# A change to a kernel

A Trainium2 kernel in raw Bass. Each change is traced through the code before it is run; then its result is given, and at the end why.

## The inputs

From the reference program:

~~~python
D_MODEL = 1024
BATCH = 1
SEQ = 512
DEPTH = 2
GRID_W = 64
CTX_LEN = 256
N_MIXERS = 2
N_SSD_LAYERS = (DEPTH + N_MIXERS - 1) // N_MIXERS
N_ATTN_LAYERS = DEPTH // N_MIXERS
EPS = 1e-6
SSD_EXPAND = 2
D_INNER = SSD_EXPAND * D_MODEL
SSD_HEADDIM = 64
SSD_HEADS = D_INNER // SSD_HEADDIM
SSD_GROUPS = 8
SSD_HPG = SSD_HEADS // SSD_GROUPS
D_STATE = 128
CONV_W = 5
SSD_CHUNK = 128
CONV_DIM = D_INNER + 2 * SSD_GROUPS * D_STATE
SSD_IN_DIM = 2 * D_INNER + 2 * SSD_GROUPS * D_STATE + 2 * SSD_HEADS
HEAD_DIM = 64
N_Q_HEADS = D_MODEL // HEAD_DIM
N_KV_HEADS = 4
Q_PER_KV = N_Q_HEADS // N_KV_HEADS
D_ATTN = N_Q_HEADS * HEAD_DIM
QKV_DIM = (N_Q_HEADS + 2 * N_KV_HEADS) * HEAD_DIM
ROPE_AXIS_DIM = HEAD_DIM // 2
ROPE_THETA = 10000.0
Q_BLOCK = 128
N_EXPERTS = 16
D_EXPERT = D_MODEL
EC_CAPACITY = 2
DEPTH_2 = 1
CHUNK = 64
N_MEM = 256
BRANCH_WIDTH = 512
N_BRANCH = 3
LRU_WIDTH = BRANCH_WIDTH
LRU_BLOCKS = 8
LRU_BLOCK = LRU_WIDTH // LRU_BLOCKS
CONV_WIDTH = 4
LRU_C = 8.0
def setup_inputs(seed=0):
    out = dict(first_inputs(seed))
    for name, value in second_inputs(seed + 1).items():
        if name != "x":
            out[name + "_2"] = value
    return out
def setup_inputs(seed=0):
    import zlib
    import numpy as np
    out = dict(_drawn_inputs(seed))
    spreads = {}
    factors = {'attn_q_norm_w': 8.0,
     'attn_k_norm_w': 8.0,
     'lru_b_a_2': 22.642,
     'lru_b_x_2': 8.0,
     'pool_scale_2': 4.909,
     'b_gate_2': 8.0,
     'g_mix_post_2': 3.454,
     'g_mem_pre_2': 4.44,
     'g_mem_kv_2': 2.959,
     'g_mem_post_2': 13.894,
     'g_ffn_pre_2': 11.422,
     'g_ffn_post_2': 22.021}
    for name, (base, spread) in spreads.items():
        noise = np.random.default_rng([zlib.crc32(name.encode()), seed]).standard_normal(out[name].shape)
        drawn = base * np.exp(spread * noise) if base else spread * noise
        out[name] = __import__('jax').numpy.asarray(drawn.astype(out[name].dtype))
    for name, factor in factors.items():
        out[name] = (out[name] * factor).astype(out[name].dtype)
    return out
~~~

## The kernel

This version passes the check below. Parts that the changes do not touch are left out, as marked.

~~~python
import itertools
from contextlib import ExitStack
import numpy as np
import concourse.bass as bass
from concourse import mybir
F32 = mybir.dt.float32
F32R = mybir.dt.float32r
BF16 = mybir.dt.bfloat16
ALU = mybir.AluOpType
ACT = mybir.ActivationFunctionType
AX = mybir.AxisListType
P = 128
D = 1024
KD = D // P
LAT, CTX = 512, 256
# ... lines 16 to 19 left out
HALF = 512
DI = 2048
H = 32
HD = 64
# ... lines 24 to 30 left out
E = 16
NEG = -3.0e38
QH, KVH = 16, 4
# ... lines 34 to 48 left out
class Ring:
    def __init__(self, env, plan):
# ... lines 51 to 57 left out
        self.ends = []
        self.hi, self.lo = env.hi, env.lo
        self.low_p, self.high_s = env.cut_sems
        self.act, self.highs = env.nc.scalar, 0
        self.ahead = self.done_ahead = 0
        self.limit = len(plan)
    def view(self, k, a, b):
        return self.slots[:, k % SLOTS, 0:a * b].rearrange("p (a b) -> p a b", a=a)
    def take(self, marks):
        first, before = len(self.ends), self.marks
        for m in marks:
            self.marks += m
            self.ends.append([(self.done, self.marks)])
        return first, before
    def take_cut(self, chunks):
        before, blocks_before, out = self.marks, self.blocks_p, []
# ... lines 74 to 85 left out
    def cut_high(self, eng, blocks, views, m):
        k, ks, cols, _ = blocks[m]
        if m == 0 or blocks[m - 1][0] != k:
            self.wait(eng, k)
        if m >= CUTS:
            eng.wait_ge(self.done, blocks[m - CUTS][3])
        src, hi = views[k][:, ks, cols], self.part(self.hi, m, ks, cols)
        if eng is self.act:
            return eng.activation(hi, src, ACT.Copy)
        return eng.tensor_copy(hi, src)
    def cut_low(self, pool, blocks, views, m):
        k, ks, cols, _ = blocks[m]
        hi, lo = self.part(self.hi, m, ks, cols), self.part(self.lo, m, ks, cols)
        pool.tensor_tensor(lo, views[k][:, ks, cols], hi, ALU.subtract).then_inc(self.low_p, 1)
    def cut(self, pool, blocks, views):
        for m in range(len(blocks)):
            self.cut_high(pool, blocks, views, m)
# ... lines 103 to 111 stand in the diff
            pool.tensor_copy(self.part(self.hi, m, ks, cols), src[:, ks, cols])
            pool.drain()
            self.cut_low(pool, [(k, ks, cols, 0)] * (m + 1), {k: src}, m)
        self.ahead = len(blocks)
    def cut_after(self, act, blocks, views, m, marks):
        while m < len(blocks) and (m < CUTS or blocks[m - CUTS][3] <= marks):
            self.cut_high(act, blocks, views, m).then_inc(self.high_s, 1)
            m += 1
        return m
    def cut_rest(self, pool, blocks, views):
        for m in range(self.done_ahead, len(blocks)):
            self.highs += 1
            pool.wait_ge(self.high_s, self.highs)
            self.cut_low(pool, blocks, views, m)
    def part(self, x, m, ks, cols):
        a, b = ks.stop - ks.start, cols.stop - cols.start
        return x[:, m % CUTS, 0:a * b].rearrange("p (a b) -> p a b", a=a)
    def load_to(self, sp, end):
        while self.loaded < min(end, self.limit):
            k = self.loaded
            if k >= SLOTS:
                for sem, count in self.ends[k - SLOTS]:
                    sp.wait_ge(sem, count)
            src = self.plan[k]
            sp.dma_start(self.view(k, src.shape[1], src.shape[2]), src).then_inc(self.landed[k % SLOTS], 16)
            self.loaded += 1
    def wait(self, pe, k):
        pe.wait_ge(self.landed[k % SLOTS], 16 * (k // SLOTS + 1))
class Stream:
# ... lines 141 to 143 left out
    def view(self, n):
        return self.slots[n % len(self.slots)].rearrange("p (k n) -> p k n", k=4)
    def load_to(self, sp, end):
        for n in range(self.loaded, min(end, CHUNKS * E)):
# ... lines 148 to 152 left out
            if n == CHUNKS * E - 1 and self.pieces:
                for i, landed in enumerate(self.pieces):
                    ks = slice(0, 2) if i == 0 else slice(i + 1, i + 2)
                    sp.dma_start(self.view(n)[:, ks, :], src[:, ks, :]).then_inc(landed, 16)
                self.loaded = n + 1
                continue
            sp.dma_start(self.view(n), src).then_inc(self.landed[n % len(self.slots)], 16)
            self.loaded = n + 1
    def wait(self, eng, n):
        eng.wait_ge(self.landed[n % len(self.slots)], 16 * (n // len(self.slots) + 1))
class Stage:
    def __init__(self, env, base):
        self.env = env
        self.at = base
# ... lines 167 to 179 left out
        self.at = -(-self.at // 8) * 8
        self.at += int(np.prod(shape[1:]))
        return carve_r(self.env, f"{name}_{self.env.stage}", self.at - int(np.prod(shape[1:])), shape, dtype)
    def sem(self, name):
        num = self.bank[self.n]
        self.n += 1
        return self.es.enter_context(self.env.nc.semaphore(f"{name}_{self.env.stage}", num))
# ... lines 187 to 190 left out
        def _(pool):
            pool.sem_clear(range(other[0], other[-1] + 1))
# ... lines 193 to 195 left out
def carve(env, at, shape):
    size = int(np.prod(shape[1:]))
    assert at + size <= AREA
    v = env.area[0:shape[0], at:at + size]
    if len(shape) == 3:
        v = v.rearrange("p (a b) -> p a b", a=shape[1])
    elif len(shape) == 4:
        v = v.rearrange("p (a b c) -> p a b c", a=shape[1], b=shape[2])
    return v
def carve_r(env, name, at, shape, dtype=F32R):
    size = int(np.prod(shape[1:]))
    assert at + size <= AREA and at % 8 == 0, (name, at, size)
    env.tiles += 1
    return env.nc.alloc_sbuf_tensor_at(f"{name}_{env.tiles}", shape, dtype, offset=env.area_at + 4 * at)[:]
# ... lines 210 to 222 left out
    for _ in range(n):
# ... lines 224 to 234 left out
        at = 0
# ... lines 236 to 244 left out
        block = st.block()
        ps = env.ps
        @block.sync
        def _(sp):
            env.ring_.load_to(sp, 1)
            for i, s in enumerate(env.xin):
                sp.dma_start(env.x0[:, i, :], s).then_inc(env.x0_in, 16)
            env.ring_.load_to(sp, SLOTS)
# ... lines 253 to 278 left out
        def _(pe):
            pe.wait_ge(masks, 2)
            pe.wait_ge(loaded, 16 * (len(pieces) + 1))
            for t in range(tiles):
                pe.transpose(ps[:, t, 0:P], rows[:, t, :], env.ident[:]).then_inc(turned, 1)
            keep_busy(pe, env, 7, 3)
        @block.vector
        def _(dve):
            for t in range(tiles):
                dve.wait_ge(turned, t + 1)
                dve.tensor_copy(env.cols[:, t * P:(t + 1) * P], ps[:, t, 0:P]).then_inc(copied, 1)
        @block.scalar
        def _(act):
            act.wait_ge(masks, 1)
            for src, t, r, k in pieces:
                act.dma_start(rows[r:r + k, t, :], src).then_inc(loaded, 16)
            act.dma_start(env.dtb[:], ins["ssd_dt_bias"].rearrange("a b c -> a (b c)")
                          .partition_broadcast(P)).then_inc(loaded, 16)
            act.wait_ge(loaded, 16 * (len(pieces) + 1))
            act.wait_ge(copied, 1)
            for v in range(2):
                act.activation(env.cond[:, :, v], env.cols[:, 8 * v:8 * v + 8], ACT.Silu)
def col(env, name, i=0):
    a = env.col_at[name] + i
    return env.cols[:, a:a + 1]
class Modulate:
    def __init__(self, env, st, chunks, banks, keep=()):
        self.env, self.chunks, self.banks, self.keep = env, chunks, banks, keep
        self.n = len(chunks)
        self.cond, self.pick = st.sb("padded_conditions", [P, KD, 32]), st.sb("pick_rows", [P, 2])
        self.part = st.sb("partial_rows", [P, HALF])
# ... lines 310 to 313 left out
        self.m0 = env.mods
# ... lines 315 to 318 left out
    def place(self, i):
# ... lines 320 to 333 left out
    def products(self, pe, i, k):
        env, bank = self.env, self.banks[0]
# ... lines 336 to 339 left out
        env.ring_.wait(pe, k)
# ... lines 341 to 346 left out
    def copy(self, act, i):
        act.wait_ge(self.env.mod_used, self.m0 + i + 1)
# ... lines 349 to 369 left out
        env, (layer, c) = self.env, self.chunks[i]
# ... lines 371 to 381 left out
    def store(self, sp):
        for i, (layer, c) in enumerate(self.chunks):
            if c // 2 in self.keep:
                sp.wait_ge(self.added, i + 1)
                sp.dma_start(self.env.mod_dram[layer, :, c * HALF:(c + 1) * HALF], self.rows[:, self.place(i)]).then_inc(self.stored, 16)
    def kept(self, sp):
        sp.wait_ge(self.stored, 16 * sum(c // 2 in self.keep for _, c in self.chunks))
class ModulateFours:
    def __init__(self, env, st, chunks, banks, keep=()):
        self.env, self.chunks, self.banks, self.keep = env, chunks, banks, keep
# ... lines 392 to 394 left out
        self.part = st.sb("partial_rows", [P, 4, HALF])
# ... lines 396 to 399 left out
        self.m0 = env.mods
# ... lines 401 to 404 left out
    def place(self, i):
# ... lines 406 to 421 left out
    def products(self, pe, i, k):
        env, bank = self.env, self.banks[0]
# ... lines 424 to 460 left out
        env = self.env
# ... lines 462 to 482 left out
def prologue(env, base, hT):
    ps, ring = env.ps, env.ring_
# ... lines 485 to 487 left out
    with Stage(env, base) as st:
        mod = Modulate(env, st, [(0, c) for c in (0, 2, 1, 3)], (4, 5))
        whole = st.sb("features", [P, 4, HALF])
# ... lines 491 to 493 left out
        scaled, turned, out, high, low = (st.sem("rows_scaled"), st.sem("turned"), st.sem("features_out"), st.sem("high_parts"),
                                          st.sem("low_parts"))
        at = [mod.end(i) for i in range(mod.n)]
        block = st.block()
        @block.sync
        def _(sp):
            mod.start(sp)
            ring.load_to(sp, len(ring.ends) + SLOTS)
        @block.gpsimd
        def _(pool):
            mod.prepare(pool)
            for n, (o, m, u, k) in enumerate(groups):
                pool.wait_ge(out, n + 1)
                pool.tensor_copy(hh[:, k, o:o + m], whole[:, n % 4, 0:m]).then_inc(high, 1)
# ... lines 508 to 583 left out
def products(pe, out, x, y, start, stop):
    if not isinstance(x, tuple):
        return pe.matmul(out, x, y, start=start, stop=stop)
    for n, (a, b) in enumerate(((x[0], y[0]), (x[0], y[1]), (x[1], y[0]))):
        mm = pe.matmul(out, a, b, start=start and n == 0, stop=stop and n == 2)
    return mm
def norm_turn(env, base, src, hT, groups, width=D, token_out=None, load=None, keep=None, ssd=False, ahead=(), first=None, tiled=False):
    parts = isinstance(hT, tuple)
    ps, ring = env.ps, env.ring_
    nt = sum(g[1] for g in groups)
    kd = width // P
    with Stage(env, base) as st:
# ... lines 596 to 608 left out
        whole = st.sb("features", [P, 2, HALF]) if parts else None
        kept = st.sem("copy_kept")
        parted, inverse, high = st.sem("parts_made"), st.sem("rstd_ready"), st.sem("high_parts")
# ... lines 612 to 616 left out
        block = st.block()
# ... lines 618 to 636 left out
        def _(pool):
            if ssd:
                pool.wait_ge(d_in, 16)
                for i in range(nt):
                    pool.wait_ge(xt_in[i % 2], 16 * (i // 2 + 1))
                    v = xb[:, i % 2, :].rearrange("p (h e) -> p h e", e=HD)
                    pool.tensor_tensor(v, v, dsk.unsqueeze(2).broadcast_to([P, H, HD]), ALU.mult).then_inc(dx, 1)
            if ahead:
                if tiled:
                    pool.wait_ge(scaled, nt)
                ring.cut_ahead(pool, ahead)
# ... lines 648 to 786 left out
def ssd_project(env, t, base):
    ps, ring, ins = env.ps, env.ring_, env.ins
    nz, nx = DI // HALF, (DI + 2 * G * NS) // HALF
    ft = nx * 4
    with Stage(env, base) as st:
# ... lines 792 to 811 left out
        first, at = len(ring.ends), []
        parts = [[(all_k, slice(0, 2 * H), 2)]] + [marked(HALF)] * nz + [[(all_k, slice(f * P, (f + 1) * P), 2) for f in range(4)]] * nx
        m0, b0, blocks = ring.marks, ring.blocks_p, []
# ... lines 815 to 819 left out
        views = {k: ring.view(k, KD, 2 * H if n == 0 else HALF) for n, k in enumerate(sorted({b[0] for b in blocks}))}
# ... lines 821 to 824 left out
        block = st.block()
# ... lines 826 to 929 left out
        def _(pool):
            mod.prepare(pool)
            ring.cut(pool, blocks, views)
# ... lines 933 to 1019 left out
    ps = env.ps
# ... lines 1021 to 1068 left out
        block = st.block()
# ... lines 1070 to 1313 left out
def project_add(env, base, X, hT, kd, gate=None, norm=None, load=None, out=None, ahead=None):
    ps, ring = env.ps, env.ring_
# ... lines 1316 to 1324 left out
        cuts, m0, b0 = ring.take_cut([[(slice(k, k + 2), slice(0, HALF), NL if c == nk - 1 and k + 2 == ks else 1)
                                       for k in range(0, ks, 2)] for _ in range(2) for c, ks in enumerate(sizes)])
        views = {cuts[0][0] + n: ring.view(cuts[0][0] + n, sizes[n % nk], HALF) for n in range(2 * nk)}
# ... lines 1328 to 1330 left out
        block = st.block()
        @block.gpsimd
        def _(pool):
            ring.cut_rest(pool, cuts, views)
# ... lines 1335 to 1348 left out
        def _(pe):
            for m, (_, ks, cols, _) in enumerate(cuts):
                n, q = m // pairs, m % pairs
                pe.wait_ge(ring.low_p, b0 + m + 1)
                hi, lo = (ring.part(x, m, ks, cols) for x in (ring.hi, ring.lo))
                for j in range(NL):
                    for k in (2 * q, 2 * q + 1):
                        mm = products(pe, ps[:, 4 * n + j, :], tuple(x[:, k, j * P:(j + 1) * P] for x in hT),
                                      (hi[:, k % 2, :], lo[:, k % 2, :]), k == 0, k == kd - 1)
                    if q == pairs - 1 or j == NL - 1:
                        mm.then_inc(ring.done, 1)
# ... lines 1360 to 1418 left out
def project_add_turn(env, base, X, hT, kd, norm, parts, gain, ahead, keep=None, memory=None):
    ps, ring = env.ps, env.ring_
    with Stage(env, base) as st:
# ... lines 1422 to 1424 left out
        ss, ms = st.sb("mean_squares", [P, 3, NL]), st.sb("row_mean_squares", [P, NL])
# ... lines 1426 to 1428 left out
        scaled, turned, high, parted = st.sem("rows_scaled"), st.sem("turned"), st.sem("high_parts"), st.sem("parts_made")
# ... lines 1430 to 1437 left out
        cuts, m0, b0 = ring.take_cut(chunks)
        views = {cuts[0][0] + n: ring.view(cuts[0][0] + n, kd if n < 2 else KD, HALF) for n in range(len(chunks))}
# ... lines 1440 to 1442 left out
        block = st.block()
        @block.gpsimd
        def _(pool):
            ring.cut_rest(pool, cuts, views)
            ring.cut_ahead(pool, ahead, cuts)
        @block.sync
        def _(sp):
            sp.dma_start(spread, norm.partition_broadcast(P)).then_inc(row_in, 16)
            ring.load_to(sp, len(ring.ends) + SLOTS)
            if keep is not None:
                sp.wait_ge(summed, NL)
                sp.dma_start(keep.rearrange("t p d -> p t d"), X[:, 0:NL, :]).then_inc(kept, 16)
                sp.wait_ge(kept, 16)
# ... lines 1456 to 1575 left out
        def _(dve):
# ... lines 1577 to 1600 left out
            def lows(ks):
# ... lines 1602 to 1630 left out
def gate_out(env, base, y, rstd, parts, X, gates, load):
    ps, ring = env.ps, env.ring_
# ... lines 1633 to 1635 left out
    with Stage(env, base) as st:
# ... lines 1637 to 1640 left out
        eps_in, turned, high, low = st.sem("eps_in"), st.sem("banks_turned"), st.sem("high_parts"), st.sem("low_parts")
        rows_in, x_in, out = st.sem("rows_in"), st.sem("x_in"), st.sem("products_out")
        cuts, m0, b0 = ring.take_cut([[(slice(k, k + 2), slice(0, HALF), NT if c == 1 and k == KD - 2 else 1)
                                       for k in range(0, KD, 2)] for _ in range(2) for c in range(2)])
        views = {cuts[0][0] + n: ring.view(cuts[0][0] + n, KD, HALF) for n in range(4)}
# ... lines 1646 to 1648 left out
        block = st.block()
# ... lines 1650 to 1714 left out
        def _(act):
            def cut(m):
                k, ks, cols, _ = cuts[m]
                if m == 0 or cuts[m - 1][0] != k:
                    ring.wait(act, k)
                if m >= CUTS:
                    act.wait_ge(ring.done, cuts[m - CUTS][3])
                hi = ring.part(ring.hi, m, ks, cols)
                for q in range(2):
                    mm = act.activation(hi[:, q, :], views[k][:, ks.start + q, :], ACT.Copy, scale=gain(m, q))
                mm.then_inc(ring.high_s, 1)
# ... lines 1726 to 1740 left out
        def _(dve):
            def lows(p):
# ... lines 1743 to 1784 left out
def dispatch(env, layer, X, nt, start, rest, top, first_rows):
    ps = env.ps
# ... lines 1787 to 1790 left out
    with Stage(env, nt * D) as st:
# ... lines 1792 to 1819 left out
        block = st.block()
        parts = [(0, 6, 0, NL)] + ([(1, 0, 0, NC)] if nt > NL else [])
        @block.sync
        def _(sp):
            sp.dma_start(rw, env.ins["moe_router_w"][layer].rearrange("(k p) e -> p k e", p=P)).then_inc(w_in, 16)
            if nt > NL:
                sp.dma_start(env.sum_dram[layer][0:nt * P, :].rearrange("(t p) d -> p t d", p=P), X[:, 0:nt, :]).then_inc(kept, 16)
            start(sp)
            sp.wait_ge(stored, 16 * nt)
            rest(sp)
            if nt > NL:
                sp.wait_ge(kept, 16)
        @block.gpsimd
        def _(pool):
            pool.memset(rws, 0.0).then_inc(padded, 1)
            pool.memset(aff, -1.0).then_inc(cleared, 1)
            pool.wait_ge(stored, 16 * nt)
            if nt > NL:
                pool.wait_ge(kept, 16)
            pool.wait_ge(listed, 1)
            lists, n = env.picks if nt > NL else env.spots, first_rows.shape[0]
            pool.indirect_dma_start(out=first_rows, out_offset=None, in_=env.xn_dram[layer],
                                    in_offset=bass.IndirectOffsetOnAxis(ap=lists[0:n, 0:1], axis=0)).then_inc(env.gathered[0], 16)
# ... lines 1843 to 1913 left out
        def _(dve):
# ... lines 1915 to 1993 left out
            first, second = ((by_half[:, a:a + E], by_half[:, a + 64:a + 64 + E]) for a in (0, 32))
# ... lines 1995 to 1999 left out
            place = token if nt > NL else env.tokens[:]
# ... lines 2001 to 2018 left out
def experts_columns(env, layer, X, nt, stream):
    ps, ring = env.ps, env.ring_
    L, R = PICK
    ctx = nt > NL
    segs = [(0, L)] + ([(L, R)] if ctx else [])
    S = sum(m for _, m in segs)
    with Stage(env, 0) as st:
# ... lines 2026 to 2030 left out
        if ctx:
            sc, gc = st.sb("context_silu", [2 * R, HALF]), st.sb("context_gate", [2 * R, HALF])
            hTc = st.sb("context_hidden_turned", [P, 4, 2 * R])
            yc = [st.sb(f"context_rows{i}", [2 * R, HALF]) for i in range(2)]
# ... lines 2035 to 2045 left out
        block = st.block()
# ... lines 2047 to 2227 left out
def experts_combined(env, layer, X, stream, hidden, gain, follow, base):
    ps, ring = env.ps, env.ring_
    L = PICK[0]
    with Stage(env, NL * D) as st:
# ... lines 2232 to 2248 left out
        flipped, high, parted = st.sem("rows_turned"), st.sem("high_parts"), st.sem("parts_made")
        st.at = base
        part = follow(st, parted)
        block = st.block()
# ... lines 2253 to 2276 left out
        def _(pool):
            pool.iota(tokens_, pattern=[[1, LAT]], base=0, channel_multiplier=0,
                      allow_small_or_imprecise_dtypes=True).then_inc(numbered, 1)
            for p in range(1, E // 2):
                pool.wait_ge(turned, p)
                where = bass.IndirectOffsetOnAxis(ap=env.spots[:, p:p + 1], axis=0)
                pool.indirect_dma_start(out=rows_in, out_offset=None, in_=env.xn_dram[layer],
                                        in_offset=where).then_inc(gathered[0], 16)
            pool.wait_ge(read, 2 * E)
            part.cut_early(pool)
            part.gpsimd(pool)
        @block.tensor
        def _(pe):
# ... lines 2290 to 2320 left out
            for e in range(E):
# ... lines 2322 to 2339 left out
                for c in range(2):
                    last = (e, c) == (E - 1, 1)
                    if not last:
                        stream.wait(pe, CHUNKS * e + 4 + c)
# ... lines 2344 to 2362 left out
        def _(act):
# ... lines 2364 to 2393 left out
            for k in range(KD):
                act.wait_ge(flipped, k + 1)
                act.activation(hidden[0][:, k, :], ps[:, k, :], ACT.Copy, scale=gain(k)).then_inc(high, 1)
            part.scalar(act)
        @block.vector
        def _(dve):
# ... lines 2400 to 2443 left out
            for k in range(KD):
                dve.wait_ge(high, k + 1)
                dve.scalar_tensor_tensor(hidden[1][:, k, :], ps[:, k, :], gain(k), hidden[0][:, k, :], ALU.mult,
                                         ALU.subtract).then_inc(parted, 1)
            part.vector(dve)
def expert_stream(env, layer):
    area = [carve(env, AREA - (i + 1) * SLOT, [P, SLOT]) for i in range(6)]
    ring = [env.ring[:, (env.moe_at[layer] + c) % SLOTS, :] for c in range(SLOTS)]
# ... lines 2452 to 2461 left out
    at, rows = (KD * PICKS, PICKS) if nt > NL else (NL * D + KD * P, P)
# ... lines 2463 to 2468 left out
def project(env, base, jobs, mix=None):
    with Stage(env, base) as st:
        part = project_in(env, st, jobs, mix)
        block = st.block()
# ... lines 2473 to 2477 left out
def project_in(env, st, jobs, mix=None, parted=None, cut_first=0):
    ps, ring = env.ps, env.ring_
    part = Env()
    part.first = len(ring.ends)
    left = st.sem("sums_copied")
    closes = lambda kd, ks: ks.stop == kd
    cuts, m0, b0 = ring.take_cut([[(ks, cols, len(groups) if closes(kd, ks) else 1) for ks, cols, groups in blocks]
                                  for kd, _, blocks in jobs])
    views = {cuts[0][0] + c: ring.view(cuts[0][0] + c, kd, width) for c, (kd, width, _) in enumerate(jobs)}
# ... lines 2487 to 2507 left out
    def gpsimd(pool):
        for m in range(done_ahead, len(cuts)):
            ring.highs += 1
            pool.wait_ge(ring.high_s, ring.highs)
# ... lines 2512 to 2516 left out
        at = env.col_at["lru_a_param_2"]
# ... lines 2518 to 2553 left out
    def tensor(pe):
        g = m = 0
        for kd, _, blocks in jobs:
            for ks, cols, groups in blocks:
                pe.wait_ge(ring.low_p, b0 + m + 1)
# ... lines 2559 to 2573 left out
    def scalar(act):
        g, marks = 0, m0
        if cut_first:
            ring.wait(act, cuts[cut_first][0])
# ... lines 2578 to 2581 left out
        for kd, _, blocks in jobs:
# ... lines 2583 to 2593 left out
    part.sync, part.gpsimd, part.vector, part.tensor, part.scalar = sync, gpsimd, vector, tensor, scalar
    part.cut_early = cut_early
    return part
ALL_K = slice(0, KD)
def features(h, cols, tok, copies):
    return ALL_K, cols, [(lambda k, w: (w, tuple(x[:, k, tok] for x in h)), cols.stop - cols.start, tok.stop - tok.start, copies)]
def tokens(h, cols, tiles):
    groups = [((lambda k, w, t=t: (tuple(x[:, k, t * P:(t + 1) * P] for x in h), w)), P, cols.stop - cols.start, copies)
              for t, copies in tiles]
    step = min(KD, CUT // (cols.stop - cols.start))
    return [(slice(k, k + step), cols, groups) for k in range(0, KD, step)]
def tile(f):
# ... lines 2606 to 2612 stand in the diff
        prob, pT = st.sb("probabilities", [P, 2, 2, LAT]), st.sb("probabilities_turned", [P, 2, 2, LAT])
        spread = st.sb("inverses_spread", [P, 2, 2 * P])
        stat = st.sb("row_stats", [P, 4, 4, 2])
# ... lines 2616 to 2618 left out
        block = st.block()
        tiles = lambda n: n % NL + 1
        keys = lambda n: tiles(n) * P
        both = lambda n: ps[:, 2 * (n % 2):2 * (n % 2) + 2, 0:keys(n)]
        rows = [slice(r * HD, (r + 1) * HD) for r in range(2)]
# ... lines 2624 to 2629 stand in the diff
                p, t, m = n // NL, n % NL, keys(n)
                if n >= 2:
                    pe.wait_ge(pT_a, n - 1)
                    pe.wait_ge(pT_v, n - 1)
                for r in range(2):
                    pe.matmul(both(n)[:, r, :], env.ident_b[:], mask[:, t, 0:m], start=True, stop=False, skip_group_check=True)
# ... lines 2636 to 2686 left out
        def _(dve):
# ... lines 2688 to 2698 left out
            def scale_out(m):
# ... lines 2700 to 2703 left out
                dve.tensor_tensor(oT[:, m // 2, a:a + 2 * P], b[:, 0:2 * P], spread[:, m % 2, :], ALU.mult).then_inc(scaled, 1)
# ... lines 2705 to 2714 left out
def attend_heads(env, base, heads, keys, scale, width):
    ps = env.ps
    kt, n_steps = keys // P, NL * len(heads)
    with Stage(env, base) as st:
# ... lines 2719 to 2723 left out
        outs, high, left = st.sem("outputs"), st.sem("outputs_high"), st.sem("outputs_left")
        block = st.block()
# ... lines 2726 to 2731 left out
        def _(sp):
            env.ring_.load_to(sp, len(env.ring_.ends) + SLOTS)
        @block.gpsimd
        def _(pool):
            env.ring_.cut_ahead(pool, [(slice(k, k + 2), slice(0, HALF)) for k in range(0, 4, 2)])
# ... lines 2737 to 2768 left out
        def _(act):
# ... lines 2770 to 2772 left out
            def leave(h):
                act.wait_ge(outs, h + 1)
                act.activation(heads[h][3][0], ps[0:width, 6 + h % 2, :], ACT.Copy).then_inc(high, 1)
# ... lines 2776 to 2790 left out
        def _(dve):
# ... lines 2792 to 2797 left out
            def leave(h):
                dve.wait_ge(high, h + 1)
                hi, lo = heads[h][3]
                dve.tensor_tensor(lo, ps[0:width, 6 + h % 2, :], hi, ALU.subtract).then_inc(left, 1)
# ... lines 2802 to 2816 left out
def attend_pairs(env, base, pairs, keys, scale, qT, q_parts, kT, k_parts):
    ps = env.ps
    kt = keys // P
    n_units = NL * len(pairs)
    with Stage(env, base) as st:
        prob = st.sb("probabilities", [P, 2, 2 * keys])
        pT = st.sb("probabilities_turned", [P, 2, 2 * keys])
        whole = st.sb("outputs", [P, 2, 2 * P])
# ... lines 2825 to 2828 left out
        outs, scaled, high, left = st.sem("outputs"), st.sem("outputs_scaled"), st.sem("outputs_high"), st.sem("outputs_left")
        queries, keys_ = st.sem("queries_halved"), st.sem("keys_halved")
        block = st.block()
# ... lines 2832 to 2840 left out
        def _(sp):
            env.ring_.load_to(sp, len(env.ring_.ends) + SLOTS)
        @block.gpsimd
        def _(pool):
            for p in range(1, len(pairs)):
                if p % 2 == 0:
                    g = p // 2
                    pool.tensor_copy(k_parts[0][:, g, :], kT[:, g, :])
                    pool.drain()
                    pool.tensor_tensor(k_parts[1][:, g, :], kT[:, g, :], k_parts[0][:, g, :], ALU.subtract).then_inc(keys_, 1)
                pool.tensor_copy(q_parts[0][:, p, :], qT[:, p, :])
                pool.drain()
                pool.tensor_tensor(q_parts[1][:, p, :], qT[:, p, :], q_parts[0][:, p, :], ALU.subtract).then_inc(queries, 1)
            env.ring_.cut_ahead(pool, [(slice(k, k + 2), slice(0, HALF)) for k in range(0, 8, 2)])
# ... lines 2855 to 2985 left out
def project_qkv(env, base, X, mc, q, kv, h, qT, kT, halved):
    ps, ins, ring = env.ps, env.ins, env.ring_
    half = HD // 2
    ns, quarter = [NT * KVH, 32, 32], NL * half
    jobs = [(kv, 0, NT), (q, 0, NL), (q, HALF, NL)]
    with Stage(env, base) as st:
# ... lines 2992 to 2996 left out
        high, lows = st.sem("first_high_parts"), st.sem("first_low_parts")
# ... lines 2998 to 3000 left out
        xn, whole, ms = st.sb("rows_scaled", [P, 2, D]), st.sb("features", [P, 2, HALF]), st.sb("row_mean_squares", [P, NT])
# ... lines 3002 to 3006 left out
        cuts, m0, b0, ahead = [], ring.marks, ring.blocks_p, 0
# ... lines 3008 to 3018 left out
        views = {k: ring.view(k, KD, HALF) for k in sorted({c[0] for c in cuts})}
        block = st.block()
# ... lines 3021 to 3059 left out
        def _(pool):
            mod.prepare(pool)
            for m in range(ahead, len(cuts)):
                ring.highs += 1
                pool.wait_ge(ring.high_s, ring.highs)
                ring.cut_low(pool, cuts, views, m)
# ... lines 3066 to 3314 left out
class Gates:
    def __init__(self, env, st, h, chunks, banks, bufs, gs=None):
        ring = env.ring_
        self.env, self.h, self.chunks, self.banks, self.bufs = env, h, chunks, banks, bufs
# ... lines 3319 to 3321 left out
        self.first, self.cut = len(ring.ends), 0
        self.cuts, self.m0, self.b0 = ring.take_cut([[(ALL_K, tile(f), 1) for f in range(4)] for _ in chunks])
        self.views = {self.first + c: ring.view(self.first + c, KD, HALF) for c in range(len(chunks))}
    def highs(self, act, units):
        self.cut = self.env.ring_.cut_after(act, self.cuts, self.views, self.cut, self.m0 + units)
    def low(self, pool, u):
        ring = self.env.ring_
        ring.highs += 1
        pool.wait_ge(ring.high_s, ring.highs)
        ring.cut_low(pool, self.cuts, self.views, u)
    def products(self, pe, u):
        ring = self.env.ring_
        if u >= 2:
            pe.wait_ge(self.ready, u - 1)
        pe.wait_ge(ring.low_p, self.b0 + u + 1)
        hi, lo = (ring.part(x, u, ALL_K, tile(u % 4)) for x in (ring.hi, ring.lo))
        for k in range(KD):
            mm = products(pe, self.env.ps[:, self.banks[u % 2], :], (hi[:, k, :], lo[:, k, :]), tuple(x[:, k, :] for x in self.h),
                          k == 0, k == KD - 1)
        mm.then_inc(ring.done, 1)
    def sigmoid(self, act, u):
        dg, n = self.chunks[u // 4] // 3, self.chunks[u // 4] % 3
        act.wait_ge(self.env.ring_.done, self.m0 + u + 1)
# ... lines 3345 to 3350 left out
        ring = self.env.ring_
# ... lines 3352 to 3361 left out
    ps, ins = env.ps, env.ins
# ... lines 3363 to 3369 left out
        block = st.block()
        @block.sync
        def _(sp):
            gates.store(sp)
        @block.gpsimd
        def _(pool):
            for u in range(gates.n):
                gates.low(pool, u)
# ... lines 3378 to 3439 left out
def index_masks(env, base, qi, ki, wi, mask, pooled, yT, r, h, chunks):
    ps = env.ps
    heads, chunk, top_k = 8, 64, 128
    with Stage(env, base) as st:
# ... lines 3444 to 3451 left out
        block = st.block()
        order = [(t, h) for t in range(NL) for h in range(heads)]
        @block.sync
        def _(sp):
            sp.dma_start(wp, env.ins["w_pool_2"][0].rearrange("g c d -> c g d")).then_inc(w_in, 16)
            gates.store(sp)
# ... lines 3458 to 3480 left out
        def _(pool):
            for u in range(gates.n):
                gates.low(pool, u)
# ... lines 3484 to 3502 left out
        def _(dve):
            dve.tensor_scalar(w8, wi, heads ** -0.5, None, ALU.mult)
            n = 0
            for t in range(NL):
# ... lines 3507 to 3530 left out
                dve.tensor_tensor(mask[:, t, 0:keys], a, s, ALU.is_ge)
                dve.drain()
                dve.tensor_scalar(mask[:, t, 0:keys], mask[:, t, 0:keys], -1e30, None, ALU.mult)
def merge(env, base, branches, acc, merged, memory):
    ps, ring = env.ps, env.ring_
    with Stage(env, base) as st:
# ... lines 3537 to 3541 left out
        nm, width = len(mem_src), len(mem_src) * P
        ss = st.sb("memory_mean_square", [P, nm])
# ... lines 3544 to 3550 stand in the diff
        @block.sync
        def _(sp):
            for c in range(6):
                if c >= 2:
                    sp.wait_ge(used, 4 * (c - 1))
                sp.dma_start(gs[:, c % 2, :, :], env.gate_dram[4 * c:4 * c + 4, :, :].rearrange("f p t -> p f t")).then_inc(gates_in[c % 2], 16)
                if c == 0:
                    for i, src in enumerate(mem_src):
                        sp.dma_start(mem[:, i, :], src).then_inc(mem_in, 16)
                ring.load_to(sp, first + c + SLOTS)
# ... lines 3561 to 3569 stand in the diff
                act.activation(squares, mem[:, i, :], ACT.Square, scale=float(D) ** -0.5, accum_out=ss[:, i:i + 1]).then_inc(mem_squared, 1)
            act.wait_ge(mem_eps, 1)
            act.activation(ss, ss, ACT.Sqrt).then_inc(mem_rooted, 1)
            act.wait_ge(mem_inverse, 1)
# ... lines 3574 to 3583 stand in the diff
                pe.wait_ge(mem_scaled, nm)
                for k in range(4 * a, 4 * a + 4):
                    for i in range(nm):
                        tr = pe.transpose(mem_at(k)[:, i * P:(i + 1) * P], mem[:, i, k * P:(k + 1) * P], env.ident[:])
# ... lines 3588 to 3606 stand in the diff
        @block.vector
        def _(dve):
            def lows_of_memory(a):
                for k in range(4 * a, 4 * a + 4):
# ... lines 3611 to 3616 stand in the diff
            dve.reciprocal(ss, ss).then_inc(mem_inverse, 1)
            for c in range(6):
                dg, n = c // 3, c % 3
# ... lines 3620 to 3622 left out
                for f in range(4):
                    dve.wait_ge(ring.done, m0 + 4 * c + f + 1)
# ... lines 3625 to 3638 left out
def ffn_hidden(env, base, h, a):
    ps, ring = env.ps, env.ring_
    tiles = FF // P
    sizes = [min(4, tiles - 4 * c) for c in range(-(-tiles // 4))]
    with Stage(env, base) as st:
        sg = st.sb("silu_gate", [P, 4, LAT])
        whole = st.sbr("hidden", [P, 2, LAT], F32)
        act_s, used = st.sem("silu_done"), st.sem("ups_used")
        cuts, m0, b0 = ring.take_cut([[(ALL_K, tile(f), 1) for f in range(m)] for m in sizes for _ in range(2)])
        views = {cuts[0][0] + n: ring.view(cuts[0][0] + n, KD, sizes[n // 2] * P) for n in range(2 * len(sizes))}
        block = st.block()
        @block.sync
        def _(sp):
            ring.load_to(sp, len(ring.ends) + SLOTS)
        @block.tensor
        def _(pe):
            for c, m in enumerate(sizes):
                for part in range(2):
                    for f in range(m):
# ... lines 3658 to 3660 left out
                        pe.wait_ge(ring.low_p, b0 + n + 1)
# ... lines 3662 to 3669 left out
        def _(pool):
            ring.cut_rest(pool, cuts, views)
            ring.cut_ahead(pool, [(slice(k, k + 2), slice(0, HALF)) for k in range(0, 6, 2)], cuts)
        @block.scalar
        def _(act):
            n = ring.cut_after(act, cuts, views, ring.done_ahead, m0)
            for c, m in enumerate(sizes):
                for f in range(m):
                    act.wait_ge(ring.done, m0 + 8 * c + f + 1)
                    if c >= 1:
                        act.wait_ge(used, 4 * (c - 1) + f + 1)
                    act.activation(sg[:, f, :], ps[:, f, :], ACT.Silu).then_inc(act_s, 1)
                    n = ring.cut_after(act, cuts, views, n, m0 + 8 * c + f + 1)
                for f in range(m):
                    n = ring.cut_after(act, cuts, views, n, m0 + 8 * c + m + f + 1)
        @block.vector
        def _(dve):
            for c, m in enumerate(sizes):
                for f in range(m):
                    dve.wait_ge(ring.done, m0 + 8 * c + m + f + 1)
# ... lines 3690 to 3696 left out
def build(nc, ins, out):
    env = Env()
    env.nc, env.ins, env.out, env.stage, env.col_at = nc, ins, out, 0, {}
    def dram(name, shape):
        return nc.dram_tensor(name, shape, F32).ap()
    env.mod_dram = dram("mod_rows_dram", (2, 2, 6 * D))
    env.gate_dram = dram("gate_dram", (24, P, LAT))
    env.rows_dram = dram("rows_dram", (NL, P, D))
# ... lines 3705 to 3713 left out
    with ExitStack() as es:
# ... lines 3715 to 3736 left out
        env.marks = es.enter_context(nc.semaphore("matmul_marks"))
# ... lines 3738 to 3818 left out
        whole = {n: carve(env, a, shape) for n, (a, _, shape) in places.items()}
# ... lines 3820 to 3822 left out
        oT = carve_r(env, "outputs_high", NL * D, [P, KD, LAT]), carve_r(env, "outputs_low", top, [P, KD, LAT])
# ... lines 3824 to 3832 left out
        NLD = NL * D
        hp = tuple(carve_r(env, "h_parts", (1 + n) * NLD, [P, KD, LAT]) for n in range(2))
        spent = at = 3 * NLD
        part, place = {}, {}
# ... lines 3837 to 3851 left out
        vT = carve(env, AREA - LAT, [P, LAT])
# ... lines 3853 to 3863 left out
        mix.wg, mix.ua = carve(env, place["yb"], [P, 2, 4 * P]), carve(env, place["yb"] + 8 * P, [P, 4, LAT])
        mix.lx, mix.pool, mix.softplus = part["lx"], part["pool"], carve(env, AREA - LAT - 8, [P, 4])
        scratch = place["yb"] + 8 * P + 4 * LAT
        moe(env, 1, X, NL, stream, hp, lambda k: col(env, "g_mix_pre_2", k),
            lambda st, parted: project_in(env, st, jobs, mix, parted, cut_first=2), scratch)
        recurrence(env, scratch, mix.wg, mix.ua, mix.softplus, part["gate"], part["ya"], hp, (0, 1), vT, part["v"], part["wi"])
# ... lines 3870 to 3883 stand in the diff
        oT = tuple(carve_r(env, "outputs_parts", at + (8 + 4 * n) * LAT, [P, 4, LAT]) for n in range(2))
        at += 16 * LAT
        project_add_turn(env, 5 * NLD, X, mT, KD, ins["g_mix_post_2"][0], hp, lambda k: col(env, "g_mem_pre_2", k),
                         [(ALL_K, tile(f)) for f in range(2)], memory=(mh, kT, v, NM))
        project(env, at, [(KD, HALF, [features(hp, tile(f), all_, copy_to(qT[:, f, :])) for f in range(4)])])
        heads = [(qT[:, h, :], kT[:, h, :], [v[:, m, h * P:(h + 1) * P] for m in range(NM)], tuple(x[:, h, :] for x in oT)) for h in range(4)]
        attend_heads(env, at, heads, NM * P, P ** -0.5, P)
        project_add_turn(env, at, X, oT, 4, ins["g_mem_post_2"][0], hp, lambda k: col(env, "g_ffn_pre_2", k),
                         [(ALL_K, tile(f)) for f in range(2)], keep=env.rows_dram)
        ah = tuple(carve_r(env, "hidden_parts", 3 * NLD + n * FF // P * LAT, [P, FF // P, LAT]) for n in range(2))
        ffn_hidden(env, 0, hp, ah)
        project_add(env, NLD, X, ah, FF // P, norm=ins["g_ffn_post_2"][0],
# ... lines 3896 to 3925 left out
~~~

## The check

Each version is built for the chip and then run in the instruction-level simulator with its race detector on. The run must end, and the outputs must be finite and agree with the reference within bounds. A version can fail by a data race, a semaphore race, a deadlock, NaN or inf, wrong values, a read of memory that it has not written, or a refusal by the build. The simulator fills memory that was never written with NaN and refuses most reads of bytes that still belong to an earlier tile. The race detector takes semaphore waits and drains, with what follows from them, as order. Queue order serves between TensorE's matmuls and transposes, except in the row-tile case below; on another engine it does not order a compute instruction's write after an earlier compute instruction's read, whatever the distance. It also counts as data races, when nothing orders them, two engines on one PSUM bank and 32-partition quadrant, reads included; two matmuls from different row tiles of one tiling mode into one bank and quadrant; and two Pool instructions in which different Q7 cores both read or both write the same 16 partitions, the cores being counted from each operand's start partition. A wait on an engine's compute instruction covers its earlier compute instructions. Most reads of SBUF or PSUM bytes last written under another tensor's name are refused, padding included.

## Change 1, to the kernel above

~~~diff
--- before.py
+++ after.py
@@ -103,9 +103,11 @@
             pool.drain()
             self.cut_low(pool, blocks, views, m)
     def cut_ahead(self, pool, blocks, spent=None):
-        k = len(self.ends)
-        self.wait(pool, k)
+        k = len(self.ends) - 1
         for m, (ks, cols) in enumerate(blocks):
+            if ks.start == 0 and cols.start == 0:
+                k += 1
+                self.wait(pool, k)
             if spent is not None:
                 pool.wait_ge(self.done, spent[m - CUTS][3])
             src = self.view(k, self.plan[k].shape[1], self.plan[k].shape[2])
@@ -2606,7 +2608,7 @@
     return slice(f * P, (f + 1) * P)
 def copy_to(dst, func=ACT.Copy):
     return lambda act, s: act.activation(dst, s, func)
-def attend_masked_pairs(env, base, q, k, v, mask, oT, scale):
+def attend_masked_pairs(env, base, q, k, v, mask, oT, scale, branch):
     ps = env.ps
     n_units, n_pairs = 4 * NL, 4
     with Stage(env, base) as st:
@@ -2624,6 +2626,15 @@
         @block.sync
         def _(sp):
             env.ring_.load_to(sp, len(env.ring_.ends) + SLOTS)
+        @block.gpsimd
+        def _(pool):
+            env.ring_.cut_ahead(pool, [(slice(0, 4), slice(b * 256, (b + 1) * 256)) for _ in range(2) for b in range(2)])
+            whole, high, low = branch
+            for f in range(4):
+                pool.tensor_copy(high[f], whole[:, f, :])
+            pool.drain()
+            for f in range(4):
+                pool.tensor_tensor(low[f], whole[:, f, :], high[f], ALU.subtract)
         @block.tensor
         def _(pe):
             def scores(n):
@@ -3544,7 +3555,10 @@
         mem_in, mem_squared, mem_eps, mem_rooted = st.sem("memory_in"), st.sem("memory_squared"), st.sem("memory_eps_in"), st.sem("memory_rooted")
         mem_inverse, mem_scaled, mem_turned = st.sem("memory_rstd"), st.sem("memory_scaled"), st.sem("memory_turned")
         mem_high, mem_low = st.sem("memory_high_parts"), st.sem("memory_low_parts")
-        first, m0 = ring.take([4] * 6)
+        highs, lows = st.sem("branch_high_parts"), st.sem("branch_low_parts")
+        cuts, m0, b0 = ring.take_cut([[(slice(0, 4), slice(b * 256, (b + 1) * 256), 2) for b in range(2)] for _ in range(6)])
+        first = cuts[0][0]
+        views = {first + c: ring.view(first + c, 4, HALF) for c in range(6)}
         block = st.block()
         mem_at = lambda k: ps[:, 6 + k % 2, k // 2 % 2 * width:(k // 2 % 2 + 1) * width]
         gain = lambda k: col(env, "g_mem_kv_2", k)
@@ -3561,9 +3575,17 @@
             ring.load_to(sp, len(ring.ends) + SLOTS)
         @block.gpsimd
         def _(pool):
-            env.ring_.cut_ahead(pool, [(slice(k, k + 2), slice(0, HALF)) for k in range(0, 8, 2)])
+            ring.cut_rest(pool, cuts, views)
+            ring.cut_ahead(pool, [(slice(k, k + 2), slice(0, HALF)) for k in range(0, 8, 2)], cuts)
         @block.scalar
         def _(act):
+            def cut(ms):
+                for m in ms:
+                    ring.cut_high(act, cuts, views, m).then_inc(ring.high_s, 1)
+            for n in (1, 2):
+                whole, high, _ = branches[n]
+                for f in range(4):
+                    act.activation(high[f], whole[:, f, :], ACT.Copy).then_inc(highs, 1)
             act.wait_ge(mem_in, 16 * nm)
             for i in range(nm):
                 act.drain()
@@ -3574,10 +3596,15 @@
             for i in range(nm):
                 act.activation(mem[:, i, :], mem[:, i, :], ACT.Copy, scale=ss[:, i:i + 1]).then_inc(mem_scaled, 1)
             for k in range(KD):
+                if k == 0:
+                    cut((4, 5))
+                elif k == 4:
+                    cut((6, 7, 8, 9))
                 act.wait_ge(mem_turned, k // 4 + 1)
                 if k >= 2:
                     act.wait_ge(mem_low, k - 1)
                 act.activation(mem_parts[0][:, k, :], mem_at(k), ACT.Copy, scale=gain(k)).then_inc(mem_high, 1)
+            cut((10, 11))
         @block.tensor
         def _(pe):
             def turn_memory(a):
@@ -3588,19 +3615,25 @@
                 tr.then_inc(mem_turned, 1)
             for c in range(6):
                 n = c % 3
-                ring.wait(pe, first + c)
-                w = ring.view(first + c, 4, HALF)
                 if c == 3:
                     pe.wait_ge(used, 8)
                 if c in (1, 3):
                     turn_memory(c // 2)
+                if c in (1, 2):
+                    pe.wait_ge(lows, 4 * c)
+                _, high, low = branches[n]
                 for f in range(4):
+                    m = 2 * c + f // 2
+                    if f % 2 == 0:
+                        pe.wait_ge(ring.low_p, b0 + m + 1)
+                    w = tuple(ring.part(x, m, cuts[m][1], cuts[m][2]) for x in (ring.hi, ring.lo))
                     if c in (1, 3) and f >= 2:
                         pe.wait_ge(mem_low, 4 * (c // 2) + f + 1)
                     if c >= 2:
                         pe.wait_ge(used, 4 * (c - 2) + f + 1)
                     for k in range(4):
-                        mm = pe.matmul(ps[:, 4 * (c % 2) + f, :], w[:, k, tile(f)], branches[n][:, k, :], start=k == 0, stop=k == 3)
+                        mm = products(pe, ps[:, 4 * (c % 2) + f, :], tuple(x[:, k, tile(f % 2)] for x in w), (high[k], low[k]),
+                                      k == 0, k == 3)
                     mm.then_inc(ring.done, 1)
             pe.wait_ge(used, 17)
             keep_busy(pe, env, 0, 9)
@@ -3611,6 +3644,11 @@
                     dve.wait_ge(mem_high, k + 1)
                     dve.scalar_tensor_tensor(mem_parts[1][:, k, :], mem_at(k), gain(k), mem_parts[0][:, k, :],
                                              ALU.mult, ALU.subtract).then_inc(mem_low, 1)
+            for n in (1, 2):
+                whole, high, low = branches[n]
+                for f in range(4):
+                    dve.wait_ge(highs, 4 * (n - 1) + f + 1)
+                    dve.tensor_tensor(low[f], whole[:, f, :], high[f], ALU.subtract).then_inc(lows, 1)
             dve.wait_ge(mem_squared, nm)
             dve.tensor_scalar(ss, ss, EPS, None, ALU.add).then_inc(mem_eps, 1)
             dve.wait_ge(mem_rooted, 1)
@@ -3870,14 +3908,19 @@
         mask = carve_r(env, "mask", spent, [P, NL, LAT], BF16)
         index_masks(env, place["yc"], part["qi"], part["ki"], part["wi"], mask, part["pool"], part["yb"], part["gate"], hp,
                     (2, 3, 4, 5))
-        attend_masked_pairs(env, place["yc"] + 4 * LAT, part["q"], part["k"], part["v"], mask, part["yc"], HD ** -0.5)
-        mT = tuple(carve_r(env, "merged_parts", spent + n * NLD, [P, KD, LAT]) for n in range(2))
         NM = 2
         mem_parts_at = -(-(place["yc"] + 4 * LAT) // 8) * 8
+        mem_at = NLD + 4 * LAT * 2 + 2 * LAT + 8
+        quarter = lambda at: carve_r(env, "branch_high", at, [P, LAT])
+        high_at = {"ya": [spent + 4 * LAT + f * LAT for f in range(4)], "yb": [spent + 12 * LAT + f * LAT for f in range(4)],
+                   "yc": [spent + 20 * LAT, spent + 21 * LAT, mem_parts_at + 2 * NM * D, mem_at + NM * D]}
+        branches = [(part[n], [quarter(at) for at in high_at[n]],
+                     [carve_r(env, "branch_low", place[n] + f * LAT, [P, LAT]) for f in range(4)]) for n in ("ya", "yb", "yc")]
+        attend_masked_pairs(env, place["yc"] + 4 * LAT, part["q"], part["k"], part["v"], mask, part["yc"], HD ** -0.5, branches[0])
+        mT = tuple(carve_r(env, "merged_parts", spent + n * NLD, [P, KD, LAT]) for n in range(2))
         mh = tuple(carve_r(env, "memory_parts", mem_parts_at + n * NM * D, [P, KD, NM * P]) for n in range(2))
-        mem_at = NLD + 4 * LAT * 2 + 2 * LAT + 8
-        merge(env, NLD, [part["ya"], part["yb"], part["yc"]], carve(env, spent + 2 * NLD, [P, 4, LAT]), mT,
-              (carve(env, mem_at, [P, NM, D]), mh, carve(env, mem_at + NM * D, [P, D]),
+        merge(env, NLD, branches, carve(env, spent + 2 * NLD, [P, 4, LAT]), mT,
+              (carve(env, mem_at, [P, NM, D]), mh, carve(env, mem_parts_at + NM * D, [P, D]),
                [ins["mem_2"][0, i * P:(i + 1) * P, :] for i in range(NM)]))
         at = 3 * NLD
         qT, kT, v = carve(env, at, [P, 4, LAT]), carve(env, at + 4 * LAT, [P, 4, NM * P]), carve(env, at + 6 * LAT, [P, NM, LAT])
~~~

### Trace

1. Hunks in order.
- `cut_ahead`: `k` starts at `len(self.ends) - 1`, and steps with a landed wait at each block whose `ks.start` and `cols.start` are both 0.
- `attend_masked_pairs`: new argument `branch`; a Pool body cuts four weight blocks over two chunks and splits branch ya into `high[f]` and `low[f]`.
- `merge` setup: semaphores `highs`, `lows`; `take` becomes `take_cut` with 12 blocks of 4x256, 2 marks each.
- `merge` Pool: `cut_rest`, then `cut_ahead(..., cuts)`.
- `merge` Act: high parts of branches 1 and 2, then cuts 4-5, 6-9, 10-11.
- `merge` PE: waits on `lows` and `ring.low_p`; three-product matmuls into the same banks.
- `merge` DVE: eight in-place subtractions into `low[f]`.
- Caller: places for high and low quarters; the squares scratch moves to `mem_parts_at + NM * D`.

2. `cut_ahead` with old callers. Blocks such as `(slice(k, k + 2), slice(0, HALF))` meet `ks.start == 0 and cols.start == 0` at m=0 only, so k = len(ends) as before. `[(ALL_K, tile(f)) for f in range(2)]` has column starts 0 and 128: one step. The new call has (0,0), (0,256), (0,0), (0,256): k = len(ends) for m=0,1 and len(ends)+1 for m=2,3. These match cuts 0-3 of `merge`, provided the next plan entries are its chunks, as the old `ring.take([4] * 6)` implies. Each block is 4*256 = 1024 elements, like 2*512 and 8*128 elsewhere. Closes.

3. Pool in the attention stage. The copy writes `high[f]`, `pool.drain()` follows, then `low[f] = whole - high[f]`. `low[f]` is at `place["ya"] + f * LAT`, the very bytes of `whole[:, f, :]`. Does a write follow an unordered read? The drain separates the copies' reads from the subtraction's writes, and each subtraction reads and writes the same element positions. Cross-core staleness, which the Trainium skill's GPSIMD page warns about, does not arise: operands all start at partition 0, and the drain stands between. All operands are SBUF. The final subtractions carry no semaphore, yet `merge` reads them in another stage; `index_masks` likewise ends on an uncounted DVE write to `mask`, which the attention matmul reads next. Stage exit must therefore order stages, though its lines are left out.

4. Is `ya` high on live bytes? NLD = 4096, LAT = 512, spent = 12288. The mask is 2048 bf16, that is 1024 words from spent. The ya quarters cover spent+2048 to spent+4096, past the mask. Whether q, k or v occupies those words depends on left-out placement lines. No printed line shows a clash.

5. High places in `merge`. mT[0] is spent+0..4096, mT[1] spent+4096..8192, acc spent+8192..10240. ya highs are mT[0] features 4-7; yb highs (spent+6144..8192) are mT[1] features 4-7; two yc highs follow acc at spent+10240 and +10752. Can mT overwrite a high still needed? Features 4-7 belong to dg=1 and can be final only at c=5, after `dve.wait_ge(ring.done, m0 + 4*5 + f + 1)`. PE finishes in program order, so c=3 (ya) and c=4 (yb) have been read. The exact output lines are left out, but the gating wait is printed. The fit of yc's two quarters below ya rests on unseen placement.

6. The other two yc quarters. mh spans mem_parts_at to +4096; quarter 2 starts at +4096. mem is at 4096+4096+1024+8 = 9224 to 11272; quarter 3 is 11272..11784, below spent, and 11272 is a multiple of 8. Old squares vacated it. New squares occupy mem_parts_at+2048..3072, which is mh[1] features 0-3. Could the DVE lows write them while Act still writes squares? DVE first waits `mem_high`, incremented by later Act instructions, and such a wait covers Act's earlier ones. Nothing reads squares. Closes.

7. Alignment: `carve_r` demands `at % 8 == 0`, and `branch_low` uses raw `place[n]`. The printed rounding of `mem_parts_at` raises the question whether `place["yc"]` is a multiple of 8. LAT multiples are. The placement lines are left out, so this stays a residual risk, not a finding. Likewise two more semaphores in a bank of unseen length.

8. Branch split in `merge`. Act writes highs for n=1 then n=2, count 1..8. DVE waits `4 * (n - 1) + f + 1`: 1 first, 5 at the start of yc, 8 last. Its in-place write follows Act's read of the same quarter. PE waits `lows` 4 at c=1 and 8 at c=2; c=4 and c=5 follow. No Act work precedes these highs, so DVE cannot stall there.

9. Ring cuts. CUTS must be 4 if `spent[m - CUTS]` is to pair the four blocks ahead with the last four cuts; the starting index 4 of Act's cuts agrees with four blocks ahead. First trip, m=4: landed first+2, `done >= m0+2`; m=5 needs m0+4. PE at c=0 needs only b0+1, b0+2 and ya, so both arrive. Pool then makes lows 4 and 5 after `high_s`.

10. Middle trip. Act at k=4: cut 6 needs m0+6, cut 7 m0+8. c=1 f=2,3 wait `mem_low` 3 and 4; Act has already issued k=0..3 highs. Cuts 8 and 9 need m0+10 and m0+12, all of c=2. That needs cuts 4-5, `lows` 8, and `used` 1..4 from DVE c=0. Could c=2 need mem features 4-7? `turn_memory(1)` comes only at c=3, so no cycle. Then PE waits `used` 8 and turns the rest, and Act continues k=4..7.

11. Last trip. Cuts 10 and 11 need m0+14 and m0+16; c=3 f=2,3 wait `mem_low` 7 and 8, following k=7, which Act has done. PE c=4 uses cuts 8-9, c=5 cuts 10-11. Pool's `cut_ahead` waits m0+18, 20, 22, 24; 12 is a multiple of 4, so slots agree. Slot reuse by Act over Pool's earlier read is ordered: the low's `low_p` releases PE, whose `done` Act awaits.

12. SP: after loading gates for c=3 it may wait for chunk 2's release; that needs only cuts 4-5. At c=4 it waits `used` 12 and chunk 3's cuts, which follow c=2. No circle, given that release counts cuts (left out).

13. PE operands: `cuts[m]` for f=0..3 in c gives m=2c,2c,2c+1,2c+1; `tile(f % 2)` picks columns 0:128 or 128:256 of a 256-wide part. `products` sums hi·hi, hi·lo, lo·hi, starting only at k=0, n=0. 24 `done` increments match 12 blocks of 2 marks. Banks and their `used` and `mem_low` waits are unchanged. Values hold.

14. Names: whole is read only before its low is written; mT and later tiles are written before their reads. No refused read is visible.

15. Weighing: no printed line yields a fault. The riskiest access is the ya/yb highs inside mT, closed by the DVE's `ring.done` wait at c=5; the in-place lows are closed by the drain and by `highs`. The remaining risk is unseen placement and semaphore space. The forecast is a pass.

Verdict before the run: it passes the check (chance of passing: 77 in 100).

### Result

The version passed the check. It also gave the right result on a Trainium2 chip.

## Why change 1 passed

A near version failed with a data race:

~~~text
RaceCondition: Single-core race (core 0)
WRITE(area) without proper synchronization with prior op READ(branch_high_47_21094) which is DVE instruction #1787, but this WRITE is only synchronized with DVE instructions through #1779.
Prior Instruction I-22277 : DVE TensorTensor wait:S[branch_high_parts_16]>=8 out=[dt.float32r@branch_low_51_21098_set:[[512, 128], [1, 512]]] in=[dt.float32@area_set+29544:[[34848, 128], [1, 512]], dt.float32r@branch_high_47_21094_set:[[512, 128], [1, 512]]] op=AluOpType.subtract  update:S[branch_low_parts_16]++1
[cut]
~~~

From that version to this one:

~~~diff
--- before.py
+++ after.py
@@ -3921,5 +3921,5 @@
         mh = tuple(carve_r(env, "memory_parts", mem_parts_at + n * NM * D, [P, KD, NM * P]) for n in range(2))
         merge(env, NLD, branches, carve(env, spent + 2 * NLD, [P, 4, LAT]), mT,
-              (carve(env, mem_at, [P, NM, D]), mh, carve(env, mem_at + NM * D, [P, D]),
+              (carve(env, mem_at, [P, NM, D]), mh, carve(env, mem_parts_at + NM * D, [P, D]),
                [ins["mem_2"][0, i * P:(i + 1) * P, :] for i in range(NM)]))
         at = 3 * NLD
~~~

The tightest place is `yc`'s last high quarter. It is put at `mem_at + NM * D`, where the squares scratch stood in the kernel before the change. Act writes that quarter in the new loop and afterwards runs `act.activation(squares, mem[:, i, :], ACT.Square, ...)`. No wait stands between them on DVE's `dve.tensor_tensor(low[f], whole[:, f, :], high[f], ALU.subtract)`.

The near version left the squares at that address. Its message names the DVE subtraction waiting for `branch_high_parts_16` >= 8, the eighth high part (`yc`, f = 3), and an unordered write to `area`. The writer is cut off; it is likely the Square activation, since only the scratch address differs. By the code it would also replace values that PE needs at c = 2 and 5; not run on a chip.

`carve(env, mem_parts_at + NM * D, [P, D])` moves the 1024 words onto `mem_parts[1]`, features 0 to 3. DVE writes those only after `dve.wait_ge(mem_high, k + 1)`, and those increments follow the squares on Act. The deciding rule is the check's, shown by the message: a write needs order after another engine's earlier read. Before the change no quarter shared the scratch.

The trace in hindsight. Step 6 decided it: it put quarter 3 at 11272..11784, saw that the squares had left, and closed the new scratch by `mem_high`. Recounted, these hold: mem 9224..11272, squares at `mem_parts_at` + 2048..3072. One detail is false: step 12 says that chunk 3's cuts follow c = 2, but they are cuts 6 and 7, which by step 10 wait only for `done` m0+6 and m0+8, that is c = 1; its finding of no circle stands. Step 15 names the `ya`/`yb` highs as riskiest, while the near failure concerned the address in step 6. Steps 3, 4, 5, 7 and 12 lean partly on left-out lines, and step 9 infers CUTS. The pass settles the doubts on placement, the `% 8` alignment and semaphore space for this build.

To carry over. When a change gives a new tensor the address of an existing scratch buffer, check that the scratch moves too, or that waits or drains, with what follows from them, order its writes after every earlier read of the new tensor, on whatever engine.
